# Moving the cross-tile part of the RMS-norm sum of squares from TensorE accumulation to VectorE adds, for the second norm of each layer, the first norm of layer 1 and the final norm

A Trainium2 kernel in raw Bass, reviewed for correctness before it was run.

## The reference

~~~python
import math
import jax, jax.numpy as jnp
from jax import lax
import numpy as np
D_MODEL = 1024
BATCH = 1
SEQ = 256
DEPTH = 2
MIX_WIDTH = D_MODEL
GROUP_WIDTH = MIX_WIDTH // 4
HEAD_DIM = 64
H_A = GROUP_WIDTH // HEAD_DIM
H_IDX = 4
D_IDX = 64
TOPK_MAX = 256
H_B = GROUP_WIDTH // HEAD_DIM
MLA_Q_RANK = 256
MLA_KV_RANK = 128
MLA_NOPE = 64
MLA_ROPE = 32
MLA_V = 64
ROPE_THETA = 10000.0
H_C = GROUP_WIDTH // HEAD_DIM
S5_GROUP_CH = 16
S5_GROUPS = GROUP_WIDTH // S5_GROUP_CH
S5_STATE = 64
REL_BUCKETS = 32
REL_MAX_DIST = 128
PEER_HEADS = 8
PEER_KEYS = 128
PEER_N = PEER_KEYS * PEER_KEYS
PEER_DKEY = 256
PEER_TOPK = 16
PEER_CHUNK = 128
Q_BLOCK = 128
EPS = 1e-6
IN_SIZES = (H_A * HEAD_DIM, H_A * HEAD_DIM, H_A * HEAD_DIM,
            H_IDX * D_IDX, D_IDX, H_IDX,
            MLA_Q_RANK, MLA_KV_RANK, MLA_ROPE,
            H_C * HEAD_DIM, H_C * HEAD_DIM, H_C * HEAD_DIM, H_C,
            GROUP_WIDTH)
IN_WIDTH = sum(IN_SIZES)
kernel_name = "hybrid_dsa_mla_fox_s5_peer_block"
def rmsnorm(x, g):
    xf = x.astype(jnp.float32)
    y = xf * lax.rsqrt(jnp.mean(xf * xf, axis=-1, keepdims=True) + EPS)
    return (y * g.astype(jnp.float32)).astype(x.dtype)
def rel_bucket(n):
    max_exact = REL_BUCKETS // 2
    n = jnp.maximum(n, 0)
    nf = jnp.maximum(n, 1).astype(jnp.float32)
    log_ratio = jnp.log(nf / max_exact) / math.log(REL_MAX_DIST / max_exact)
    large = max_exact + (log_ratio * (REL_BUCKETS - max_exact)).astype(jnp.int32)
    return jnp.where(n < max_exact, n, jnp.minimum(large, REL_BUCKETS - 1))
def rope(x, pos):
    half = x.shape[-1] // 2
    freqs = ROPE_THETA ** (-jnp.arange(half, dtype=jnp.float32) / half)
    ang = pos.astype(jnp.float32)[..., None] * freqs
    cos, sin = jnp.cos(ang)[:, :, None, :], jnp.sin(ang)[:, :, None, :]
    x1, x2 = x[..., :half], x[..., half:]
    return jnp.concatenate([x1 * cos - x2 * sin, x1 * sin + x2 * cos], axis=-1).astype(x.dtype)
def blocked_causal_attention(q, k, v, scale, bias_fn=None):
    S = q.shape[1]
    outs = []
    for i in range(S // Q_BLOCK):
        q0, q1 = i * Q_BLOCK, (i + 1) * Q_BLOCK
        logits = jnp.einsum('bqhd,bkhd->bhqk', q[:, q0:q1], k[:, :q1]).astype(jnp.float32) * scale
        if bias_fn is not None:
            logits = logits + bias_fn(q0, q1)
        causal = (q0 + jnp.arange(Q_BLOCK))[:, None] >= jnp.arange(q1)[None, :]
        logits = jnp.where(causal, logits, -jnp.inf)
        p = jax.nn.softmax(logits, axis=-1).astype(v.dtype)
        outs.append(jnp.einsum('bhqk,bkhd->bqhd', p, v[:, :q1]))
    return jnp.concatenate(outs, axis=1)
def dsa_attention(q, k, v, q_idx, k_idx, w_idx, positions, rel_bias):
    S = q.shape[1]
    topk = min(TOPK_MAX, S // 4)
    scale = HEAD_DIM ** -0.5
    gather = jax.vmap(lambda table, idx: table[idx])
    outs = []
    for i in range(S // Q_BLOCK):
        q0, q1 = i * Q_BLOCK, (i + 1) * Q_BLOCK
        kk = min(topk, q1)
        tq = q0 + jnp.arange(Q_BLOCK)
        causal = tq[:, None] >= jnp.arange(q1)[None, :]
        dots = jnp.einsum('bqhd,bkd->bqhk', q_idx[:, q0:q1], k_idx[:, :q1])
        score = jnp.einsum('bqh,bqhk->bqk', w_idx[:, q0:q1], jax.nn.relu(dots)).astype(jnp.float32)
        score = jnp.where(causal, score, -jnp.inf)
        _, sel = lax.top_k(score, kk)
        valid = sel <= tq[None, :, None]
        k_sel = gather(k, sel)
        v_sel = gather(v, sel)
        dist = positions[:, q0:q1, None] - gather(positions, sel)
        bias = jnp.swapaxes(rel_bias[rel_bucket(dist)], -1, -2)
        logits = (jnp.einsum('bqhd,bqkhd->bqhk', q[:, q0:q1], k_sel).astype(jnp.float32) * scale
                  + bias.astype(jnp.float32))
        logits = jnp.where(valid[:, :, None, :], logits, -jnp.inf)
        p = jax.nn.softmax(logits, axis=-1).astype(v.dtype)
        outs.append(jnp.einsum('bqhk,bqkhd->bqhd', p, v_sel))
    return jnp.concatenate(outs, axis=1)
def mla_attention(cq, ckv, kr, q_norm_g, kv_norm_g, w_uq, w_ukv, positions):
    B, S, _ = cq.shape
    q = (rmsnorm(cq, q_norm_g) @ w_uq).reshape(B, S, H_B, MLA_NOPE + MLA_ROPE)
    kv = (rmsnorm(ckv, kv_norm_g) @ w_ukv).reshape(B, S, H_B, MLA_NOPE + MLA_V)
    q = jnp.concatenate([q[..., :MLA_NOPE], rope(q[..., MLA_NOPE:], positions)], axis=-1)
    k_rope = jnp.broadcast_to(rope(kr[:, :, None, :], positions), (B, S, H_B, MLA_ROPE))
    k = jnp.concatenate([kv[..., :MLA_NOPE], k_rope], axis=-1)
    v = kv[..., MLA_NOPE:]
    return blocked_causal_attention(q, k, v, (MLA_NOPE + MLA_ROPE) ** -0.5)
def forgetting_attention(q, k, v, f_logit, b_f):
    log_f = jax.nn.log_sigmoid(f_logit.astype(jnp.float32) + b_f.astype(jnp.float32))
    cum = jnp.swapaxes(jnp.cumsum(log_f, axis=1), 1, 2)
    def bias_fn(q0, q1):
        return cum[:, :, q0:q1, None] - cum[:, :, None, :q1]
    return blocked_causal_attention(q, k, v, HEAD_DIM ** -0.5, bias_fn)
def _complex_scan_combine(e1, e2):
    a1r, a1i, b1r, b1i = e1
    a2r, a2i, b2r, b2i = e2
    return (a2r * a1r - a2i * a1i,
            a2r * a1i + a2i * a1r,
            a2r * b1r - a2i * b1i + b2r,
            a2r * b1i + a2i * b1r + b2i)
def s5_layer(u, A_re, A_im, log_dt, B_re, B_im, C_re, C_im, D, w_glu, b_glu):
    Bsz, S, _ = u.shape
    f32 = jnp.float32
    u32 = u.astype(f32)
    ug = u32.reshape(Bsz, S, S5_GROUPS, S5_GROUP_CH)
    lam_re, lam_im = A_re.astype(f32), A_im.astype(f32)
    dt = jnp.exp(log_dt.astype(f32))[:, None]
    mag = jnp.exp(lam_re * dt)
    a_re, a_im = mag * jnp.cos(lam_im * dt), mag * jnp.sin(lam_im * dt)
    den = lam_re * lam_re + lam_im * lam_im
    coef_re = ((a_re - 1.0) * lam_re + a_im * lam_im) / den
    coef_im = (a_im * lam_re - (a_re - 1.0) * lam_im) / den
    Br, Bi = B_re.astype(f32), B_im.astype(f32)
    bb_re = coef_re[..., None] * Br - coef_im[..., None] * Bi
    bb_im = coef_re[..., None] * Bi + coef_im[..., None] * Br
    bu_re = jnp.einsum('bsgh,gph->bsgp', ug, bb_re)
    bu_im = jnp.einsum('bsgh,gph->bsgp', ug, bb_im)
    elems = (jnp.broadcast_to(a_re, bu_re.shape), jnp.broadcast_to(a_im, bu_im.shape), bu_re, bu_im)
    _, _, x_re, x_im = lax.associative_scan(_complex_scan_combine, elems, axis=1)
    y = (jnp.einsum('bsgp,ghp->bsgh', x_re, C_re.astype(f32))
         - jnp.einsum('bsgp,ghp->bsgh', x_im, C_im.astype(f32)))
    y = y.reshape(Bsz, S, GROUP_WIDTH) + D.astype(f32) * u32
    g = jax.nn.gelu(y)
    out = g * jax.nn.sigmoid(g @ w_glu.astype(f32) + b_glu.astype(f32))
    return out.astype(u.dtype)
def hybrid_mixer(h, positions, rel_bias, w_in, mla_q_norm_g, mla_kv_norm_g, mla_w_uq, mla_w_ukv,
                 fox_b_f, s5_A_re, s5_A_im, s5_log_dt, s5_B_re, s5_B_im, s5_C_re, s5_C_im, s5_D,
                 s5_w_glu, s5_b_glu, group_norm_g, w_out):
    B, S, _ = h.shape
    proj = h @ w_in
    cuts = [int(v) for v in np.cumsum(IN_SIZES)[:-1]]
    (a_q, a_k, a_v, i_q, i_k, i_w, b_cq, b_ckv, b_kr,
     c_q, c_k, c_v, c_f, d_u) = jnp.split(proj, cuts, axis=-1)
    def heads(t, n):
        return t.reshape(B, S, n, -1)
    y_a = dsa_attention(heads(a_q, H_A), heads(a_k, H_A), heads(a_v, H_A),
                        heads(i_q, H_IDX), i_k, i_w, positions, rel_bias)
    y_b = mla_attention(b_cq, b_ckv, b_kr, mla_q_norm_g, mla_kv_norm_g, mla_w_uq, mla_w_ukv, positions)
    y_c = forgetting_attention(heads(c_q, H_C), heads(c_k, H_C), heads(c_v, H_C), c_f, fox_b_f)
    y_d = s5_layer(d_u, s5_A_re, s5_A_im, s5_log_dt, s5_B_re, s5_B_im, s5_C_re, s5_C_im, s5_D,
                   s5_w_glu, s5_b_glu)
    groups = jnp.stack([y_a.reshape(B, S, GROUP_WIDTH), y_b.reshape(B, S, GROUP_WIDTH),
                        y_c.reshape(B, S, GROUP_WIDTH), y_d], axis=2)
    groups = rmsnorm(groups, group_norm_g.reshape(4, GROUP_WIDTH))
    return groups.reshape(B, S, MIX_WIDTH) @ w_out
def peer_ffn(h, w_q, sk1, sk2, u_tab, v_tab):
    B, S, Dm = h.shape
    t = h.reshape(-1, Dm)
    T = t.shape[0]
    q = (t @ w_q).reshape(T, PEER_HEADS, 2, PEER_DKEY // 2)
    s1 = jnp.einsum('thd,kd->thk', q[:, :, 0], sk1).astype(jnp.float32)
    s2 = jnp.einsum('thd,kd->thk', q[:, :, 1], sk2).astype(jnp.float32)
    v1, i1 = lax.top_k(s1, PEER_TOPK)
    v2, i2 = lax.top_k(s2, PEER_TOPK)
    cand = (v1[..., :, None] + v2[..., None, :]).reshape(T, PEER_HEADS, PEER_TOPK * PEER_TOPK)
    vc, ic = lax.top_k(cand, PEER_TOPK)
    expert = (jnp.take_along_axis(i1, ic // PEER_TOPK, axis=-1) * PEER_KEYS
              + jnp.take_along_axis(i2, ic % PEER_TOPK, axis=-1))
    gate = jax.nn.softmax(vc, axis=-1)
    def chunk(args):
        tc, ec, gc = args
        a = jnp.einsum('td,thkd->thk', tc, u_tab[ec]).astype(jnp.float32)
        w = (gc * jax.nn.gelu(a)).astype(tc.dtype)
        return jnp.einsum('thk,thkd->td', w, v_tab[ec])
    n_chunks = T // PEER_CHUNK
    y = lax.map(chunk, (t.reshape(n_chunks, PEER_CHUNK, Dm),
                        expert.reshape(n_chunks, PEER_CHUNK, PEER_HEADS, PEER_TOPK),
                        gate.reshape(n_chunks, PEER_CHUNK, PEER_HEADS, PEER_TOPK)))
    return y.reshape(B, S, Dm)
def setup_inputs(seed: int = 0) -> dict:
    key = jax.random.key(seed)
    keys = jax.random.split(key, 40)
    counter = [0]
    f32 = jnp.float32
    def nk():
        k = keys[counter[0]]
        counter[0] += 1
        return k
    def nrm(shape, scale):
        return jax.random.normal(nk(), shape, f32) * scale
    def gain(shape):
        return 1.0 + nrm(shape, 0.05)
    L = DEPTH
    x = nrm((BATCH, SEQ, D_MODEL), 1.0)
    c = nrm((BATCH, D_MODEL), 1.0)
    offs = jax.random.randint(nk(), (BATCH, 1), 0, 1024, dtype=jnp.int32)
    positions = offs + jnp.arange(SEQ, dtype=jnp.int32)[None, :]
    rel_bias = nrm((REL_BUCKETS, H_A), 0.5)
    ada_w = nrm((L, D_MODEL, 6 * D_MODEL), 0.5 * D_MODEL ** -0.5)
    ada_b = nrm((L, 6 * D_MODEL), 0.01)
    norm1_g = gain((L, D_MODEL))
    w_in = nrm((L, D_MODEL, IN_WIDTH), D_MODEL ** -0.5)
    mla_q_norm_g = gain((L, MLA_Q_RANK))
    mla_kv_norm_g = gain((L, MLA_KV_RANK))
    mla_w_uq = nrm((L, MLA_Q_RANK, H_B * (MLA_NOPE + MLA_ROPE)), MLA_Q_RANK ** -0.5)
    mla_w_ukv = nrm((L, MLA_KV_RANK, H_B * (MLA_NOPE + MLA_V)), MLA_KV_RANK ** -0.5)
    fox_b_f = jax.random.uniform(nk(), (L, H_C), f32, 1.0, 4.0)
    s5_A_re = -0.5 + nrm((L, S5_GROUPS, S5_STATE), 0.01)
    s5_A_im = jnp.pi * jnp.arange(S5_STATE, dtype=f32) + nrm((L, S5_GROUPS, S5_STATE), 0.01)
    s5_log_dt = jax.random.uniform(nk(), (L, S5_GROUPS), f32, math.log(1e-3), math.log(1e-1))
    s5_B_re = nrm((L, S5_GROUPS, S5_STATE, S5_GROUP_CH), S5_GROUP_CH ** -0.5)
    s5_B_im = nrm((L, S5_GROUPS, S5_STATE, S5_GROUP_CH), S5_GROUP_CH ** -0.5)
    s5_C_re = nrm((L, S5_GROUPS, S5_GROUP_CH, S5_STATE), S5_STATE ** -0.5)
    s5_C_im = nrm((L, S5_GROUPS, S5_GROUP_CH, S5_STATE), S5_STATE ** -0.5)
    s5_D = nrm((L, GROUP_WIDTH), 1.0)
    s5_w_glu = nrm((L, GROUP_WIDTH, GROUP_WIDTH), GROUP_WIDTH ** -0.5)
    s5_b_glu = nrm((L, GROUP_WIDTH), 0.01)
    group_norm_g = gain((L, MIX_WIDTH))
    w_out = nrm((L, MIX_WIDTH, D_MODEL), MIX_WIDTH ** -0.5)
    norm2_g = gain((L, D_MODEL))
    peer_w_q = nrm((L, D_MODEL, PEER_HEADS * PEER_DKEY), D_MODEL ** -0.5)
    peer_subkeys1 = nrm((L, PEER_KEYS, PEER_DKEY // 2), (PEER_DKEY // 2) ** -0.5)
    peer_subkeys2 = nrm((L, PEER_KEYS, PEER_DKEY // 2), (PEER_DKEY // 2) ** -0.5)
    peer_u = nrm((L, PEER_N, D_MODEL), D_MODEL ** -0.5)
    peer_v = nrm((L, PEER_N, D_MODEL), 1.0)
    final_g = gain((D_MODEL,))
    return {"x": x, "c": c, "positions": positions, "rel_bias": rel_bias,
            "ada_w": ada_w, "ada_b": ada_b, "norm1_g": norm1_g, "w_in": w_in,
            "mla_q_norm_g": mla_q_norm_g, "mla_kv_norm_g": mla_kv_norm_g,
            "mla_w_uq": mla_w_uq, "mla_w_ukv": mla_w_ukv, "fox_b_f": fox_b_f,
            "s5_A_re": s5_A_re, "s5_A_im": s5_A_im, "s5_log_dt": s5_log_dt,
            "s5_B_re": s5_B_re, "s5_B_im": s5_B_im, "s5_C_re": s5_C_re, "s5_C_im": s5_C_im,
            "s5_D": s5_D, "s5_w_glu": s5_w_glu, "s5_b_glu": s5_b_glu,
            "group_norm_g": group_norm_g, "w_out": w_out, "norm2_g": norm2_g,
            "peer_w_q": peer_w_q, "peer_subkeys1": peer_subkeys1, "peer_subkeys2": peer_subkeys2,
            "peer_u": peer_u, "peer_v": peer_v, "final_g": final_g}
def reference(x, c, positions, rel_bias, ada_w, ada_b, norm1_g, w_in, mla_q_norm_g, mla_kv_norm_g,
              mla_w_uq, mla_w_ukv, fox_b_f, s5_A_re, s5_A_im, s5_log_dt, s5_B_re, s5_B_im,
              s5_C_re, s5_C_im, s5_D, s5_w_glu, s5_b_glu, group_norm_g, w_out, norm2_g,
              peer_w_q, peer_subkeys1, peer_subkeys2, peer_u, peer_v, final_g):
    for l in range(DEPTH):
        mod = jax.nn.silu(c) @ ada_w[l] + ada_b[l]
        sh1, sc1, g1, sh2, sc2, g2 = jnp.split(mod[:, None, :], 6, axis=-1)
        h = rmsnorm(x, norm1_g[l]) * (1.0 + sc1) + sh1
        x = x + g1 * hybrid_mixer(h, positions, rel_bias, w_in[l], mla_q_norm_g[l], mla_kv_norm_g[l],
                                  mla_w_uq[l], mla_w_ukv[l], fox_b_f[l], s5_A_re[l], s5_A_im[l],
                                  s5_log_dt[l], s5_B_re[l], s5_B_im[l], s5_C_re[l], s5_C_im[l],
                                  s5_D[l], s5_w_glu[l], s5_b_glu[l], group_norm_g[l], w_out[l])
        h = rmsnorm(x, norm2_g[l]) * (1.0 + sc2) + sh2
        x = x + g2 * peer_ffn(h, peer_w_q[l], peer_subkeys1[l], peer_subkeys2[l], peer_u[l], peer_v[l])
    return rmsnorm(x, final_g)
_drawn_inputs = setup_inputs
def setup_inputs(seed=0):
    import zlib
    import numpy as np
    out = dict(_drawn_inputs(seed))
    spreads = {}
    factors = {'mla_q_norm_g': 2.748, 's5_A_re': 8.0, 's5_b_glu': 5.42}
    for name, (base, spread) in spreads.items():
        noise = np.random.default_rng([zlib.crc32(name.encode()), seed]).standard_normal(out[name].shape)
        drawn = base * np.exp(spread * noise) if base else spread * noise
        out[name] = __import__('jax').numpy.asarray(drawn.astype(out[name].dtype))
    for name, factor in factors.items():
        out[name] = (out[name] * factor).astype(out[name].dtype)
    return out
~~~

## The kernel before

This version passed the check below.

Parts that the change does not touch are left out, as marked.

~~~python
from contextlib import ExitStack
import numpy as np
import concourse.bass as bass
from concourse import mybir
F32 = mybir.dt.float32
F32R = mybir.dt.float32r
I32 = mybir.dt.int32
U32 = mybir.dt.uint32
ALU = mybir.AluOpType
ACT = mybir.ActivationFunctionType
AX_X = mybir.AxisListType.X
P = 128
DEPTH = 2
D = 1024
KT = D // P
T = 256
TT = T // P
GW = 256
HEADS = 4
HD = 64
KV_RANK = 128
NOPE = 64
ROPE = 32
EPS = 1e-6
TOPK = 64
BUCKETS = 32
MAX_DIST = 128
NS5 = 8
C5 = 32
PH = 8
PK = 16
KEYS = 128
BIG = 1.0e30
TAKEN = -3.0e38
BLOCK = KT * P
RING = 4
SPLIT = 4
IN_NAMES = ["a_q", "a_k", "a_v", "i_q", "i_k", "i_w", "b_cq", "b_ckv", "b_kr", "c_q", "c_k", "c_v", "c_f", "d_u"]
IN_SIZES = [GW, GW, GW, HEADS * HD, HD, HEADS, GW, KV_RANK, ROPE, GW, GW, GW, HEADS, GW]
IN_AT = dict(zip(IN_NAMES, [(int(e - s), int(e)) for e, s in zip(np.cumsum(IN_SIZES), IN_SIZES)]))
PERM = [0, 2, 1, 3]
MIX_BLOCKS = ["du0", "du1", "aq0", "B0", "ik", "iq0", "B1", "iq1", "fq0", "fk0", "fk1", "fq1", "fv0", "fv1",
              "ckv", "cq0", "aq1", "cq1", "ak0", "av0", "av1", "ak1", "kr", "UQ", "UKV"]
ADA = 6 * KT
PQ = 2 * PH
MIX = len(MIX_BLOCKS) + KT
LAYER_BLOCKS = MIX + PQ + 2 * KEYS
N_MAIN = ADA + DEPTH * LAYER_BLOCKS
N_BLOCKS = N_MAIN + (DEPTH - 1) * ADA
ADA_TURNS = (0, 2, 4, 6, 9, 11, 13, 15)
EARLY = PQ + KEYS + SPLIT
LATE_PAIRS = T // 8
FIRST_LATE = KEYS - 2 * LATE_PAIRS
POOL_LOWS = PQ + FIRST_LATE + SPLIT
DVE_LOWS = EARLY - POOL_LOWS
QUADS = T // 4
LATE = KEYS - SPLIT
REGIONS = [("ss1", "act")]
# ... lines 59 to 68 left out
N_REG = len(REGIONS)
REG_POS = {n: i for i, (n, _) in enumerate(REGIONS)}
PER_TAKER = {w: sum(t == w for _, t in REGIONS) for w in ("act", "dve")}
# ... lines 72 to 81 left out
CONST_AT, N_CONST = columns([("ident", P), ("ones", P), ("iota", P),
                             ("freq", 3), ("phase", 3), ("mul", 3), ("thr", BUCKETS - 1), ("neghalf", TT)])
MIXC_AT, N_MIXC = columns([("utri", TT * T), ("causal", P + T), ("time", T)])
SMALL_AT, N_SMALL = columns([("n1g", KT), ("n2g", KT), ("adab", ADA), ("qg", 2), ("kvg", 1), ("gng", KT), ("lre", NS5),
                             ("lim", NS5), ("ldt", NS5), ("D", 2), ("bglu", 2), ("iwcf", KT * 8), ("bf", HEADS),
                             ("sk1", P), ("sk2", P)])
VEC_AT, N_VEC = columns([("c", KT), ("fg", KT), ("rel", BUCKETS * HEADS)])
INV2PI = float(np.float32(1 / (2 * np.pi)))
TWOPI = 6.283185
PI = 3.1415925
MAGIC = 12582912.0
# ... lines 93 to 124 left out
def build(nc, stream, s5w, consts, mixc, small, vec, pos, x_in, out):
    with ExitStack() as ctx:
        def sb(name, shape, dt=F32):
            return ctx.enter_context(nc.sbuf_tensor(name, shape, dt))
        def sem(name):
            return ctx.enter_context(nc.semaphore(name))
        base = (nc.sbuf_base + 31) // 32 * 32
        ctx.enter_context(nc.sbuf_tensor("slab", [P, 20480], F32))
        def at_byte(name, at, shape, dt=F32):
            return nc.alloc_sbuf_tensor_at(name, [P] + shape, dt, offset=base + at, align_bytes=32)
        KB = 1024
# ... lines 136 to 139 left out
        KM = at_byte("KM", 26 * KB, [N_MIXC])
# ... lines 141 to 160 left out
        K = sb("K", [P, N_CONST])
        S = sb("S", [P, DEPTH, N_SMALL])
        V = sb("V", [P, N_VEC])
# ... lines 164 to 269 left out
        FIRST = BUCKETS - 1 - 4 * (ADA // KT)
# ... lines 271 to 277 left out
        def small_of(l, name):
            return S[:, l, SMALL_AT[name][0]:SMALL_AT[name][1]]
        ident, ones, iota = const("ident"), const("ones"), const("iota")
        utri = const("utri").rearrange("p (j t) -> p j t", j=TT)
        causal = const("causal")
        bank = ctx.enter_context(nc.psum_tensor("bank", [P, 8, 512], F32))
        def region(p):
            return bank[:, p % 2, 0:T]
        def pair(w):
            return bank[:, 2 + 2 * w:4 + 2 * w, :].rearrange("p b c -> p (b c)")
        def turned(w):
            return pair(w).rearrange("p (q j t) -> p q j t", q=HEADS, j=TT)
        const_in, small_in, vec_in, pos_in, x_loaded = (sem(n) for n in ("const_in", "small_in", "vec_in", "pos_in", "x_loaded"))
        slot_filled = [sem(f"slot_filled{i}") for i in range(RING)]
        block_used = sem("block_used")
        s5w_in = sem("s5w_in")
        silu_ready = sem("silu_ready")
        region_filled, act_taken, dve_taken = sem("region_filled"), sem("act_taken"), sem("dve_taken")
        sq_ready, xr_ready, h_ready = sem("sq_ready"), sem("xr_ready"), sem("h_ready")
        rope_arg, rope_sin, rope_ready = sem("rope_arg"), sem("rope_sin"), sem("rope_ready")
        s5_exp, s5_lr, s5_mag, trig_arg, trig_ready, trig_arg2 = (sem(n) for n in ("s5_exp", "s5_lr", "s5_mag", "trig_arg", "trig_ready", "trig_arg2"))
        scanned, im_ready = sem("scanned"), sem("im_ready")
        bu_ready, bu_taken, re_ready = sem("bu_ready"), sem("bu_taken"), sem("re_ready")
        g5_ready, sq5_ready, s5_out = sem("g5_ready"), sem("sq5_ready"), sem("s5_out")
        sqB_ready, latent_ready = sem("sqB_ready"), sem("latent_ready")
        f_abs, f_exp, f_log, logf_ready, cb_ready, mc_ready = (sem(n) for n in ("f_abs", "f_exp", "f_log", "logf_ready", "cb_ready", "mc_ready"))
        dots_ready, relu_ready = sem("dots_ready"), sem("relu_ready")
        logits_ready, logits_taken, max_ready, probs_ready = (sem(n) for n in ("logits_ready", "logits_taken", "max_ready", "probs_ready"))
        pt_ready, pt_taken, pv_done, pv_taken = sem("pt_ready"), sem("pt_taken"), sem("pv_done"), sem("pv_taken")
        yss_ready, yrs_ready, yn_ready = sem("yss_ready"), sem("yrs_ready"), sem("yn_ready")
        kr_ready = sem("kr_ready")
        gate_max, gate_exp, picked, pick_ready = sem("gate_max"), sem("gate_exp"), sem("picked"), sem("pick_ready")
        a_ready, gelu_done = sem("a_ready"), sem("gelu_done")
        hot_ready, g_ready, w_ready, late_done = sem("hot_ready"), sem("g_ready"), sem("w_ready"), sem("late_done")
        hot_step, column_ready = sem("hot_step"), sem("column_ready")
        x_done, y_copied, y_turned = sem("x_done"), sem("y_copied"), sem("y_turned")
        out_ready, out_stored = sem("out_ready"), sem("out_stored")
        dve_step, act_step, zero_ready = sem("dve_step"), sem("act_step"), sem("zero_ready")
# ... lines 316 to 323 left out
        spill = nc.dram_tensor("spill", (P, HEADS * (P + T) + 3 * T), F32).ap()
# ... lines 325 to 330 left out
        def _(sp):
# ... lines 332 to 351 left out
            segment(RING, ADA, ada_used, 0)
            for l in range(DEPTH):
                segment(mix_at(l) + RING, MIX, block_used, l * MIX)
                segment(early_at(l) + RING, POOL_LOWS, lo_ready, l * POOL_LOWS)
# ... lines 356 to 399 left out
        def _(act):
            steps = [0]
            def link(ins):
                steps[0] += 1
                ins.then_inc(act_step, 1)
                act.wait_ge(act_step, steps[0])
            def take(l, name):
                p = l * N_REG + REG_POS[name]
                act.wait_ge(region_filled, p + 1)
                return region(p)
            def copy(l, name, dst, scale=1.0):
# ... lines 411 to 414 left out
            def squares(ready, l):
                for m in range(KT):
                    if ready is x_done:
                        act.wait_ge(x_done, l * KT + m + 1)
                    nc.scalar.activation(sq[:, m, :], xT[:, m, :], ACT.Square).then_inc(sq_ready, 1)
            act.wait_ge(vec_in, 16)
            act.wait_ge(zero_ready, 1)
# ... lines 422 to 440 left out
            for q in range(HEADS):
                at = VEC_AT["rel"][0] + PERM[q]
                nc.scalar.activation(t5[:, q, :], bank[:, 2 + q, 0:P + T], ACT.Identity, bias=V[:, at:at + 1]).then_inc(t5_ready, 1)
            for l in range(DEPTH):
                act.wait_ge(small_in, 16)
# ... lines 446 to 558 left out
                for m in range(KT):
                    act.wait_ge(dve_taken, taken_count(l, f"out{m}")[1])
                    nc.scalar.activation(sq[:, m, :], xT[:, m, :], ACT.Square).then_inc(sq_ready, 1)
                e0 = early_at(l)
                if l == 0:
# ... lines 564 to 617 left out
                for p in range(LATE_PAIRS):
# ... lines 619 to 631 left out
                    if n < T:
                        ins = nc.scalar.activation(g3[:, a0:a0 + 2, n:T], both[:, :, n:T], ACT.Gelu_apprx_tanh)
                    ins.then_inc(gelu_done, 1)
                act.wait_ge(w_done, l + 1)
                late = e0 + EARLY
# ... lines 637 to 647 left out
                for c in range(2):
                    nc.scalar.activation(y_rows[:, 1, c * 512:c * 512 + 512], bank[:, 6 + c, :], ACT.Copy).then_inc(y_copied, 1)
            squares(x_done, DEPTH - 1)
            act.wait_ge(region_filled, DEPTH * N_REG + 1)
            nc.scalar.activation(rstd, bank[:, 0, 0:T], ACT.Sqrt, bias=epst[:, 0:1], scale=1.0 / D).then_inc(act_taken, 1)
        @block.vector
        def _(dve):
            v = nc.vector
            steps = [0]
            def link(ins):
                steps[0] += 1
                ins.then_inc(dve_step, 1)
                dve.wait_ge(dve_step, steps[0])
            def take(l, name):
                p = l * N_REG + REG_POS[name]
                dve.wait_ge(region_filled, p + 1)
                return region(p)
            v.memset(epst, EPS).then_inc(zero_ready, 1)
# ... lines 666 to 703 left out
            with dve.Fori(0, ADA // KT, 1) as i:
                for k in range(KT):
# ... lines 706 to 709 left out
                    else:
                        ins = v.scalar_tensor_tensor(acc, ring[:, k % RING, :], siluc[:, k:k + 1], acc, ALU.mult, ALU.add)
                    ins.then_inc(ada_used, 1)
                    if k < 4:
                        dve.wait_ge(bucket_added, i * 4 + (FIRST - 3 + k))
# ... lines 715 to 723 left out
            for l in range(DEPTH):
# ... lines 725 to 728 left out
                def normed(l, which):
                    dve.wait_ge(act_taken, taken_count(l, which)[1])
                    link(v.reciprocal(rstd, rstd))
                    for k in range(KT):
                        v.tensor_tensor(sq[:, k, :], xT[:, k, :], rstd, ALU.mult).then_inc(xr_ready, 1)
                if l:
                    dve.wait_ge(mixc_in, 16 * (l + 1))
# ... lines 736 to 878 left out
                def outputs(n):
# ... lines 880 to 885 left out
                    if n >= 2:
                        dve.wait_ge(region_filled, l * N_REG + REG_POS[f"yt{n - 2}"] + 1)
                    v.tensor_tensor(y3, bank[:, 6 + i, 0:GW].rearrange("p (h d) -> p h d", h=HEADS),
                                    rs[:, 4 * i:4 * i + 4].unsqueeze(2).broadcast_to([P, HEADS, HD]), ALU.mult)\
# ... lines 890 to 949 left out
                for i in range(2):
                    v.scalar_tensor_tensor(y5[:, i, :], du[:, i, :], sm("D")[:, i:i + 1], take(l, f"y5_{i}"), ALU.mult, ALU.add)\
                        .then_inc(dve_taken, 1)
                outputs(3)
                maxima(5)
                dve.wait_ge(act_taken, taken_count(l, "glu1")[1])
                link(v.tensor_tensor(o5, g5, sg5, ALU.mult))
                v.tensor_tensor(sg5, o5, o5, ALU.mult).then_inc(sq5_ready, 1)
                scaled(3)
                outputs(4)
                scaled(4)
                dve.wait_ge(act_taken, taken_count(l, "ss5")[1])
                link(v.reciprocal(rstd, rstd))
                for i in range(2):
                    last = v.scalar_tensor_tensor(ynT[:, 6 + i, :], o5[:, i, :], sm("gng")[:, 6 + i:7 + i], rstd, ALU.mult, ALU.mult)
                last.then_inc(s5_out, 1)
                outputs(5)
                scaled(5)
                for m in range(KT):
                    v.scalar_tensor_tensor(xT[:, m, :], take(l, f"out{m}"), mod2[:, l, 2 * KT + m:2 * KT + m + 1], xT[:, m, :],
                                           ALU.mult, ALU.add).then_inc(dve_taken, 1)
                dve.wait_ge(dve_taken, taken_count(l, f"out{KT - 1}")[1])
                normed(l, "ss2")
                for k in range(KT):
                    dve.wait_ge(h_ready, 2 * KT * l + KT + k + 1)
                    link(v.tensor_copy(h_hi[:, k, :], sq[:, k, :]))
                    v.tensor_tensor(h_lo[:, k, :], sq[:, k, :], h_hi[:, k, :].bitcast(F32), ALU.subtract).then_inc(h_split, 1)
                dve.wait_ge(h_split, (l + 1) * KT)
                for i in range(TT):
                    for h in range(PH):
                        if i == 0:
                            dve.wait_ge(act_taken, taken_count(l, f"sc{h}_1")[1])
                        for w in range(2):
                            s = scores[:, i * PH + h, w * P:w * P + P]
                            vv, ii = vals[:, h, w, :], idxu[:, h, w, :]
                            link(v.max(vv[:, 0:8], s))
                            v.max_index(ii[:, 0:8], vv[:, 0:8], s)
                            link(v.match_replace(wk[:, 0:P], vv[:, 0:8], s, TAKEN))
                            link(v.max(vv[:, 8:16], wk[:, 0:P]))
                            link(v.max_index(ii[:, 8:16], vv[:, 8:16], wk[:, 0:P]))
# ... lines 990 to 1068 left out
                def ada_step(i, k):
                    dve.wait_ge(ada_filled[k % 2], i * (16 * KT // 2) + 16 * (k // 2 + 1))
                    b = ada_ring[:, k % 2, :]
                    if k == 0:
                        dve.wait_ge(ada_columns, i + (l + 1) * (ADA // KT))
                        ins = v.tensor_scalar(ada_acc[:, :], b, siluc[:, 0:1], None, ALU.mult)
                    else:
                        dve.wait_ge(ada_used, i * KT + ((l + 1) * ADA + k))
                        ins = v.scalar_tensor_tensor(ada_acc[:, :], b, siluc[:, k:k + 1], ada_acc[:, :], ALU.mult, ALU.add)
                    ins.then_inc(ada_used, 1)
                if l + 1 < DEPTH:
                    with dve.Fori(0, ADA // KT, 1) as i:
                        for j in range(20):
                            low(i, 20, j)
                            if j - 2 in ADA_TURNS:
                                ada_step(i, ADA_TURNS.index(j - 2))
                    for j in range(120, LATE):
                        low(0, 0, j)
                    add_biases(l + 1, 0)
                else:
                    with dve.Fori(0, LATE // SPLIT, 1) as i:
                        for j in range(SPLIT):
                            low(i, SPLIT, j)
                dve.wait_ge(v_used, (l + 1) * KEYS)
                for c in range(2):
                    v.tensor_copy(y_rows[:, 0, c * 512:c * 512 + 512], bank[:, 4 + c, :]).then_inc(y_copied, 1)
                for m in range(KT):
                    dve.wait_ge(y_turned, l * KT + m + 1)
                    v.scalar_tensor_tensor(xT[:, m, :], bank[:, m, 0:T],
                                           mod2[:, l, 5 * KT + m:5 * KT + m + 1], xT[:, m, :], ALU.mult, ALU.add).then_inc(x_done, 1)
                dve.wait_ge(x_done, (l + 1) * KT)
            dve.wait_ge(act_taken, DEPTH * PER_TAKER["act"] + 1)
            link(v.reciprocal(rstd, rstd))
            f0 = VEC_AT["fg"][0]
            for m in range(KT):
                last = v.scalar_tensor_tensor(hT[:, m, :], xT[:, m, :], V[:, f0 + m:f0 + m + 1], rstd, ALU.mult, ALU.mult)
            last.then_inc(out_ready, 1)
        @block.tensor
        def _(pe):
            mm = nc.tensor.matmul
            n_block = [0]
            to_free = [0]
            def free_block(first):
                if to_free[0]:
                    first.then_inc(block_used, to_free[0])
                    to_free[0] = 0
            n_block[0] = ADA
            def load():
                n = n_block[0]
                n_block[0] += 1
                pe.wait_ge(slot_filled[n % RING], 16 * (n // RING + 1))
                return ring[:, n % RING, :].rearrange("p (k c) -> p k c", k=KT)
            def free_region(l, name):
                p = l * N_REG + REG_POS[name]
                if p >= 2:
                    w, c = taken_count((p - 2) // N_REG, REGIONS[(p - 2) % N_REG][0])
                    pe.wait_ge(act_taken if w == "act" else dve_taken, c)
                return region(p)
            def project(l, name, rhs, cols=slice(0, P), rows=slice(0, P)):
                b = load()
                r = free_region(l, name)
                for k in range(KT):
                    last = mm(r[:, :], b[:, k, :], rhs[:, k, :], start=(k == 0), stop=(k == KT - 1))
                return last
            def sums_of(l, name, src, n, squares=None):
                r = free_region(l, name)
                for k in range(n):
                    if squares is not None:
                        pe.wait_ge(sq_ready, squares + k + 1)
                    last = mm(r, ones, src[:, k, :], start=(k == 0), stop=(k == n - 1))
                    if k == 0 and n > 1:
                        free_block(last)
                last.then_inc(region_filled, 1)
            def keep_running(n):
                for _ in range(n):
                    mm(bank[:, 6, 0:P], ident, ones, start=True, stop=True)
            def ada_sums(b, i, acc):
                for m in range(KT):
                    last = mm(bank[:, b, bass.ds(i * KT + m, 1)], acc[:, m * P:m * P + P], ones[:, 0:1], start=True, stop=True)
                last.then_inc(ada_columns, 1)
            pe.wait_ge(const_in, 16)
            def add_bucket(b, slot, j):
                pe.wait_ge(ge_ready, b + 1)
                pe.wait_ge(diag_ready, b + 1)
                for q in range(HEADS):
                    for part in range(2):
                        last = mm(bank[:, 2 + q, 0:P + T], diag[:, j, q, part, :], ge[:, slot, :],
                                  start=isinstance(b, int) and b + part == 0, stop=False, skip_group_check=True)
                last.then_inc(bucket_added, 1)
            for b in range(FIRST):
                add_bucket(b, b, b % 2)
            with pe.Fori(0, ADA // KT, 1) as i:
                for k in range(4):
                    add_bucket(i * 4 + (FIRST + k), k, (FIRST + k) % 2)
            for i in range(ADA // KT):
                pe.wait_ge(ada_used, i * KT + KT)
                acc = g(ACC0 + i * BLOCK, BLOCK)
                ada_sums(7, i, acc)
            pe.wait_ge(zero_ready, 1)
            for l in range(DEPTH):
                if l:
                    pe.wait_ge(x_done, l * KT)
                    n_block[0] = mix_at(l)
                pe.wait_ge(const_in, 16)
                sums_of(l, "ss1", sq, KT, 2 * KT * l)
                keep_running(30)
                pe.wait_ge(h_ready, 2 * KT * l + KT)
                def transposed(name):
                    b = load()
                    r = free_region(l, name)
                    for k in range(KT):
                        last = mm(r, b[:, k, :], hT[:, k, :], start=(k == 0), stop=(k == KT - 1))
                        if k == 0:
                            free_block(last)
                    last.then_inc(region_filled, 1)
                    to_free[0] += 1
                def by_rows(name):
                    b = load()
                    r = free_region(l, name)
                    for i in range(TT):
                        for k in range(KT):
                            last = mm(r[:, i * P:i * P + P], hT[:, k, i * P:i * P + P], b[:, k, :], start=(k == 0), stop=(k == KT - 1))
                            if k == 0:
                                free_block(last)
                    last.then_inc(region_filled, 1)
                    to_free[0] += 1
                def s5_inputs(m):
# ... lines 1196 to 1199 left out
                    for part in range(2):
                        for j in range(4):
                            last = mm(pair(part)[:, j * T:j * T + T], b[:, 4 * part + j, :], du[:, m, :], start=True, stop=True)
                            if j == 0:
                                free_block(last)
                    last.then_inc(bu_ready, 1)
                    to_free[0] += 1
                def head_logits(w, i, q_of, k_of):
                    n = (i + 1) * P
                    for q in range(HEADS):
                        h = PERM[q]
                        last = mm(pair(w)[:, q * T:q * T + n], q_of(h)[:, i * P:i * P + P], k_of(h)[:, 0:n], start=True, stop=True)
                    return last
                def half(t, h):
                    lo = (h % 2) * HD
                    return t[lo:lo + HD]
                def index_weights():
                    r = free_region(l, "iwcf")
                    w8 = small_of(l, "iwcf").rearrange("p (k c) -> p k c", k=KT)
                    pe.wait_ge(small_in, 16)
                    for i in range(TT):
                        for k in range(KT):
                            last = mm(r[:, i * 8:i * 8 + 8], hT[:, k, i * P:i * P + P], w8[:, k, :], start=(k == 0), stop=(k == KT - 1))
                    last.then_inc(region_filled, 1)
                def index_dots():
                    pe.wait_ge(bu_taken, 2 * (l + 1))
# ... lines 1226 to 1228 left out
                def forget_sums():
# ... lines 1230 to 1232 left out
                    for i in range(TT):
                        for j in range(i + 1):
                            last = mm(r[:, i * HEADS:i * HEADS + HEADS], utri[:, j, i * P:i * P + P], lg[:, j, :], start=(j == 0), stop=(j == i))
                    last.then_inc(region_filled, 1)
                def forget_columns():
                    pe.wait_ge(relu_ready, TT * (l + 1))
# ... lines 1239 to 1246 left out
                def latent_queries():
# ... lines 1248 to 1250 left out
                    for h in range(HEADS):
                        r = free_region(l, f"qB{h}")
                        for k in range(2):
                            last = mm(r, wq[:, k, h, :], cqn[:, k, :], start=(k == 0), stop=(k == 1))
                            if k == 0:
                                free_block(last)
                        last.then_inc(region_filled, 1)
                    to_free[0] += 1
                def latent_keys():
                    b = load()
                    wkv = b.rearrange("p k c -> p (k c)")
                    for h in range(HEADS):
                        r = free_region(l, f"kB{h}")
                        mm(r[0:NOPE], wkv[:, h * NOPE:h * NOPE + NOPE], ckvn, start=True, stop=True).then_inc(region_filled, 1)
                    return wkv
                def latent_values(wkv):
                    for i in range(TT):
                        r = free_region(l, f"vB{i}")
                        mm(r, ckvn[:, i * P:i * P + P], wkv[:, GW:2 * GW], start=True, stop=True).then_inc(region_filled, 1)
                    to_free[0] += 1
                def s5_outputs():
                    pe.wait_ge(re_ready, l + 1)
                    pe.wait_ge(im_ready, l + 1)
                    for m in range(2):
                        r = free_region(l, f"y5_{m}")
                        for j in range(4):
                            jj = 4 * m + j
                            for c, (w, x5) in enumerate(((csre, vre), (csim, vim))):
                                last = mm(r[C5 * j:C5 * j + C5], w[:, jj, :], x5[:, jj * T:jj * T + T], start=(c == 0), stop=(c == 1))
                        last.then_inc(region_filled, 1)
                def s5_gates():
                    pe.wait_ge(g5_ready, 2 * (l + 1))
                    for m in range(2):
                        r = free_region(l, f"glu{m}")
                        for k in range(2):
                            last = mm(r, wglu[:, k, m * P:m * P + P], g5[:, k, :], start=(k == 0), stop=(k == 1))
                        last.then_inc(region_filled, 1)
                def logits(n):
                    grp, i = n // 2, n % 2
# ... lines 1290 to 1329 left out
                def turn(n):
# ... lines 1331 to 1333 left out
                    for k in range(2):
                        last = nc.tensor.transpose(r[:, k * P:k * P + P], yrow[:, n % 2, k * P:k * P + P], ident)
                    last.then_inc(region_filled, 1)
                for n in ("du0", "du1", "aq0"):
                    transposed(n)
# ... lines 1339 to 1384 left out
                pe.wait_ge(sq5_ready, l + 1)
                sums_of(l, "ss5", sg5, 2)
                turned_probs(5)
                turn(3)
                turn(4)
                weighted(5)
                order = (6, 7, 4, 5, 0, 1, 2, 3)
                for m in range(KT):
                    b = load()
                    if m == 0:
                        pe.wait_ge(s5_out, l + 1)
                        pe.wait_ge(act_taken, taken_count(l, "yt4")[1])
                        r = region(l * N_REG + REG_POS["out0"])
                    else:
                        r = free_region(l, f"out{m}")
                    for j, k in enumerate(order):
                        if m == 0 and j == 6:
                            turn(5)
                            pe.wait_ge(act_taken, taken_count(l, "yt5")[1])
                        last = mm(r, b[:, k, :], ynT[:, k, :], start=(j == 0), stop=(j == KT - 1))
                        if j == 0:
                            free_block(last)
                    last.then_inc(region_filled, 1)
                    to_free[0] += 1
                sums_of(l, "ss2", sq, KT, 2 * KT * l + KT)
                keep_running(36)
                sk = [small_of(l, "sk1"), small_of(l, "sk2")]
                def exact(dst, hi, lo, x_hi, x_lo, start, stop, group=True):
                    mm(dst, hi, x_hi, start=start, stop=False, skip_group_check=not group)
                    mm(dst, hi, x_lo, start=False, stop=False, skip_group_check=not group)
                    return mm(dst, lo, x_hi, start=False, stop=stop, skip_group_check=not group)
                def times_h(dst, s, first=False):
                    hi, lo = [t[:, s, :].rearrange("p (k c) -> p k c", k=KT) for t in (split_hi, split_lo)]
                    for k in range(KT):
                        if first:
                            pe.wait_ge(h_split, l * KT + k + 1)
                        last = exact(dst, hi[:, k, :], lo[:, k, :], h_hi[:, k, :], h_lo[:, k, :], k == 0, k == KT - 1)
                    return last
                def keys(h):
                    pe.wait_ge(act_taken, taken_count(l, f"pq{h}_1")[1])
                    for i in range(TT):
                        r = free_region(l, f"sc{h}_{i}")
                        for w in range(2):
                            last = mm(r[:, w * P:w * P + P], qT[:, 2 * (h % 2) + w, i * P:i * P + P], sk[w], start=True, stop=True)
                        last.then_inc(region_filled, 1)
                for h in range(PH + 1):
                    for w in range(2):
                        if h < PH:
                            pe.wait_ge(lo_ready, l * POOL_LOWS + 2 * h + w + 1)
                            times_h(free_region(l, f"pq{h}_{w}"), (2 * h + w) % SPLIT, first=(h + w == 0)).then_inc(region_filled, 1)
                    if h:
                        keys(h - 1)
                pe.wait_ge(act_taken, taken_count(l, f"sc{PH - 1}_1")[1])
                pairs = KEYS // 2 * l
                def expert_rows(i, first_turn, js=range(8)):
                    for j in js:
                        pe.wait_ge(lo_ready, i * 8 + (l * POOL_LOWS + PQ + j + 1))
                        if j % 2 == 0 and not first_turn:
                            pe.wait_ge(gelu_done, i * 4 + (pairs + j // 2 - 3))
                        last = times_h(bank[:, j // 2, (j % 2) * T:(j % 2) * T + T], (PQ + j) % SPLIT)
                        if j % 2:
                            last.then_inc(a_ready, 1)
                expert_rows(0, True)
                with pe.Fori(1, 7, 1) as i:
                    expert_rows(i, False)
# ... lines 1450 to 1452 left out
                for i in range(TT):
                    for r3 in range(3):
                        last = nc.tensor.transpose(bank[:, 6 + i, r3 * P:r3 * P + P], res[:, i, r3, :], ident)
                last.then_inc(turned_picks, 1)
                expert_rows(7, False, range(4, 8))
                q0 = QUADS * l
                def gate_grids(i, q, first_turn):
# ... lines 1460 to 1463 left out
                    for t in range(4):
                        last = mm(bank[:, 4 + q % 4, t * P:t * P + P], hotB[q % 2][:, t, :], hotA[q % 2][:, t, :], start=True, stop=True)
                    last.then_inc(g_ready, 1)
                def late_rows(i, first_turn):
                    for j in range(8):
                        gate_grids(i, j, first_turn)
                        if first_turn and j < SPLIT:
                            pe.wait_ge(lo_ready, l * POOL_LOWS + PQ + FIRST_LATE + j + 1)
                        else:
                            pe.wait_ge(late_lo, i * 8 + (l * DVE_LOWS + j - SPLIT + 1))
                        if j % 2 == 0:
                            pe.wait_ge(gelu_done, i * 4 + (pairs + FIRST_LATE // 2 + j // 2 - 3))
                        last = times_h(bank[:, j // 2, (j % 2) * T:(j % 2) * T + T], (PQ + j) % SPLIT)
                        if j % 2:
                            last.then_inc(a_ready, 1)
                late_rows(0, True)
                with pe.Fori(1, QUADS // 8, 1) as i:
                    late_rows(i, False)
                pe.wait_ge(w_done, l + 1)
                pe.wait_ge(late_lo, (l + 1) * DVE_LOWS)
                for b4 in range(4):
                    mm(bank[:, 4 + b4, :], zeros[:, :], xT[:, 0:2, :], start=True, stop=False, skip_group_check=True)
                def output_rows(i, n, a0):
                    for j in range(n):
                        s = (a0 + j) % SPLIT
                        pe.wait_ge(v_ready, i * n + (l * KEYS + a0 + j + 1))
                        for r in range(TT):
                            for half_w, half_v in ((w_hi, split_hi), (w_hi, split_lo), (w_lo, split_hi)):
                                for c in range(2):
                                    last = mm(bank[:, 4 + 2 * r + c, :], half_w[:, s, r * P:r * P + P],
                                              half_v[:, s, c * 512:c * 512 + 512], start=False, stop=False, skip_group_check=True)
                        last.then_inc(v_used, 1)
                if l + 1 < DEPTH:
                    with pe.Fori(0, ADA // KT, 1) as i:
                        output_rows(i, 20, 0)
                        pe.wait_ge(ada_used, i * KT + ((l + 1) * ADA + KT))
                        ada_sums(0, i, ada_acc)
                    output_rows(0, 8, 120)
                else:
                    with pe.Fori(0, KEYS // SPLIT, 1) as i:
                        output_rows(i, SPLIT, 0)
                pe.wait_ge(y_copied, 2 * TT * (l + 1))
                for m in range(KT):
                    for r in range(TT):
                        last = nc.tensor.transpose(bank[:, m, r * P:r * P + P],
                                                   y_rows[:, r, m * P:m * P + P], ident)
                    last.then_inc(y_turned, 1)
            w, c = taken_count(DEPTH - 1, REGIONS[-1][0])
            pe.wait_ge(act_taken, c)
            for k in range(KT):
                pe.wait_ge(sq_ready, 2 * KT * DEPTH + k + 1)
                last = mm(bank[:, 0, 0:T], ones, sq[:, k, :], start=(k == 0), stop=(k == KT - 1))
            last.then_inc(region_filled, 1)
def column_block(w):
    return w.reshape(KT, P, P).transpose(1, 0, 2).reshape(P, BLOCK)
def swapped(w):
    return np.concatenate([w[:, ROPE // 2:], w[:, :ROPE // 2]], axis=1)
def layer_blocks(i, l, dst):
    n = 0
    w_in = i["w_in"][l]
    def cols(name):
        return w_in[:, IN_AT[name][0]:IN_AT[name][1]]
    kr = cols("b_kr")
    wide = {"du": cols("d_u"), "iq": cols("i_q"), "aq": cols("a_q"), "ak": cols("a_k"), "av": cols("a_v"),
            "cq": cols("b_cq"), "fq": cols("c_q"), "fk": cols("c_k"), "fv": cols("c_v")}
    for name in MIX_BLOCKS:
        if name == "ik":
            b = column_block(np.concatenate([cols("i_k"), cols("i_k")], axis=1))
        elif name == "ckv":
            b = column_block(cols("b_ckv"))
        elif name == "kr":
# ... lines 1535 to 1547 left out
        elif name == "UKV":
            w = i["mla_w_ukv"][l].reshape(KV_RANK, HEADS, 2, HD).transpose(0, 2, 1, 3).reshape(KV_RANK, 2 * GW)
            b = np.concatenate([w, np.zeros((P, BLOCK - 2 * GW), np.float32)], axis=1)
        else:
            k = int(name[2])
            b = column_block(wide[name[:2]][:, k * P:k * P + P])
# ... lines 1554 to 1597 left out
def kernel(**inputs):
# ... lines 1599 to 1618 left out
    args = [nc.dram_tensor(n, a.shape, mybir.dt.from_np(a.dtype), kind="ExternalInput").ap() for n, a in arrays.items()]
    args.append(nc.dram_tensor("y_out", (P, KT, T), F32, kind="ExternalOutput").ap())
# ... lines 1621 to 1625 left out
~~~

## The change

The sum of squares for each norm took eight accumulating TensorE matmuls against `ones`, which sat on the path just before the norm. VectorE now adds the eight square tiles into `sq[:, 0, :]` as ScalarE produces them, interleaved with the residual updates. TensorE then needs a single matmul against `ones` to reduce over partitions and broadcast. A new semaphore, `sq_summed`, tells TensorE when the folded tile is ready; the first norm of layer 0 keeps the old path.

~~~diff
--- before.py
+++ after.py
@@ -293,8 +293,9 @@
         s5w_in = sem("s5w_in")
         silu_ready = sem("silu_ready")
         region_filled, act_taken, dve_taken = sem("region_filled"), sem("act_taken"), sem("dve_taken")
         sq_ready, xr_ready, h_ready = sem("sq_ready"), sem("xr_ready"), sem("h_ready")
+        sq_summed = sem("sq_summed")
         rope_arg, rope_sin, rope_ready = sem("rope_arg"), sem("rope_sin"), sem("rope_ready")
         s5_exp, s5_lr, s5_mag, trig_arg, trig_ready, trig_arg2 = (sem(n) for n in ("s5_exp", "s5_lr", "s5_mag", "trig_arg", "trig_ready", "trig_arg2"))
         scanned, im_ready = sem("scanned"), sem("im_ready")
         bu_ready, bu_taken, re_ready = sem("bu_ready"), sem("bu_taken"), sem("re_ready")
@@ -964,11 +965,22 @@
                     last = v.scalar_tensor_tensor(ynT[:, 6 + i, :], o5[:, i, :], sm("gng")[:, 6 + i:7 + i], rstd, ALU.mult, ALU.mult)
                 last.then_inc(s5_out, 1)
                 outputs(5)
                 scaled(5)
+                def add_square(n, m):
+                    dve.wait_ge(sq_ready, KT * (n + 1) + m + 1)
+                    if m:
+                        ins = v.tensor_tensor(sq[:, 0, :], sq[:, 0, :], sq[:, m, :], ALU.add)
+                        if m < KT - 1:
+                            link(ins)
+                        else:
+                            ins.then_inc(sq_summed, 1)
                 for m in range(KT):
                     v.scalar_tensor_tensor(xT[:, m, :], take(l, f"out{m}"), mod2[:, l, 2 * KT + m:2 * KT + m + 1], xT[:, m, :],
                                            ALU.mult, ALU.add).then_inc(dve_taken, 1)
+                    if m:
+                        add_square(2 * l, m - 1)
+                add_square(2 * l, KT - 1)
                 dve.wait_ge(dve_taken, taken_count(l, f"out{KT - 1}")[1])
                 normed(l, "ss2")
                 for k in range(KT):
                     dve.wait_ge(h_ready, 2 * KT * l + KT + k + 1)
@@ -1095,8 +1107,11 @@
                 for m in range(KT):
                     dve.wait_ge(y_turned, l * KT + m + 1)
                     v.scalar_tensor_tensor(xT[:, m, :], bank[:, m, 0:T],
                                            mod2[:, l, 5 * KT + m:5 * KT + m + 1], xT[:, m, :], ALU.mult, ALU.add).then_inc(x_done, 1)
+                    if m:
+                        add_square(2 * l + 1, m - 1)
+                add_square(2 * l + 1, KT - 1)
                 dve.wait_ge(x_done, (l + 1) * KT)
             dve.wait_ge(act_taken, DEPTH * PER_TAKER["act"] + 1)
             link(v.reciprocal(rstd, rstd))
             f0 = VEC_AT["fg"][0]
@@ -1138,8 +1153,11 @@
                     last = mm(r, ones, src[:, k, :], start=(k == 0), stop=(k == n - 1))
                     if k == 0 and n > 1:
                         free_block(last)
                 last.then_inc(region_filled, 1)
+            def sum_of_squares(n, r):
+                pe.wait_ge(sq_summed, n)
+                mm(r, ones, sq[:, 0, :], start=True, stop=True).then_inc(region_filled, 1)
             def keep_running(n):
                 for _ in range(n):
                     mm(bank[:, 6, 0:P], ident, ones, start=True, stop=True)
             def ada_sums(b, i, acc):
@@ -1169,9 +1187,12 @@
                 if l:
                     pe.wait_ge(x_done, l * KT)
                     n_block[0] = mix_at(l)
                 pe.wait_ge(const_in, 16)
-                sums_of(l, "ss1", sq, KT, 2 * KT * l)
+                if l:
+                    sum_of_squares(2 * l, free_region(l, "ss1"))
+                else:
+                    sums_of(l, "ss1", sq, KT, 0)
                 keep_running(30)
                 pe.wait_ge(h_ready, 2 * KT * l + KT)
                 def transposed(name):
                     b = load()
@@ -1405,9 +1426,9 @@
                         if j == 0:
                             free_block(last)
                     last.then_inc(region_filled, 1)
                     to_free[0] += 1
-                sums_of(l, "ss2", sq, KT, 2 * KT * l + KT)
+                sum_of_squares(2 * l + 1, free_region(l, "ss2"))
                 keep_running(36)
                 sk = [small_of(l, "sk1"), small_of(l, "sk2")]
                 def exact(dst, hi, lo, x_hi, x_lo, start, stop, group=True):
                     mm(dst, hi, x_hi, start=start, stop=False, skip_group_check=not group)
@@ -1509,12 +1530,9 @@
                                                    y_rows[:, r, m * P:m * P + P], ident)
                     last.then_inc(y_turned, 1)
             w, c = taken_count(DEPTH - 1, REGIONS[-1][0])
             pe.wait_ge(act_taken, c)
-            for k in range(KT):
-                pe.wait_ge(sq_ready, 2 * KT * DEPTH + k + 1)
-                last = mm(bank[:, 0, 0:T], ones, sq[:, k, :], start=(k == 0), stop=(k == KT - 1))
-            last.then_inc(region_filled, 1)
+            sum_of_squares(2 * DEPTH, bank[:, 0, 0:T])
 def column_block(w):
     return w.reshape(KT, P, P).transpose(1, 0, 2).reshape(P, BLOCK)
 def swapped(w):
     return np.concatenate([w[:, ROPE // 2:], w[:, :ROPE // 2]], axis=1)
~~~

## The check

The check is the build for the chip, then a run in the instruction-level simulator with its race detector on. The run must end, and the outputs must be finite and agree with the reference within bounds. The ways it can end:

A. it passes
B. a data race: two accesses to the same memory (SBUF, PSUM or DRAM) that nothing orders, a PSUM bank conflict among them
C. a semaphore race: a wait that different increments can meet, or an increment or clear that is not ordered with a wait and can change what the wait sees
D. deadlock or hang: instructions wait on each other for ever, whether the build finds the cycle, the simulator stops, or the run times out
E. NaN or inf turns up in an output or on the way
F. wrong values: finite, but they differ from the reference by more than the check allows
G. a read of memory that was never written or still holds another tile's data, or an access out of bounds
H. the build refuses the kernel: no space, an operand or instruction that the hardware rules do not allow, or a check of the builder such as low-precision accumulation
I. the chip stops the program with an error

## The review, before the run

**Square tiles, ScalarE to VectorE.** ScalarE is the only engine that increments `sq_ready`, eight per norm. `add_square(n, m)` waits for `KT * (n + 1) + m + 1`. The first norm of layer 0 supplies 1 to 8. For n = 0 the waits are 9 to 16, for n = 1 they are 17 to 24, for n = 2 they are 25 to 32, and for n = 3 they are 33 to 40. These match the old TensorE thresholds `2 * KT * l + KT + k + 1`, `2 * KT * l + k + 1` for layer 1, and `2 * KT * DEPTH + k + 1`. Safe.

**The in-place running sum.** Adds m = 1 to 6 go through `link`, so each add sees the previous write of `sq[:, 0, :]`. The add at m = 7 increments `sq_summed` instead. The calls lie outside every `Fori`, so the Python step count stays right. Safe.

**`sq_summed`.** One increment per norm, from VectorE only. TensorE waits for 1 and 3 (second norms), 2 (first norm of layer 1) and 4 (final norm). Safe.

**Reuse of `sq`.** `normed` overwrites the tiles only after `act_taken` for `ss1` or `ss2`. That follows the TensorE matmul, which follows `sq_summed`. ScalarE's next squares follow later `dve_taken` or `x_done` counts. Safe.

**Cycle through the interleaved waits.** After updating tile m, VectorE waits for the square of tile m − 1. That needs only `dve_taken` of `out{m-1}`, which is already issued. `out{m+1}` needs the region of `out{m-1}`, also already taken. No cycle. The `x_done` loop has the same shape.

**Numerics and shape.** Eight fp32 tiles are summed elementwise, then reduced by one fp32 matmul with `start=True, stop=True` into a [128, 256] region, half a bank. Only the order of summation changes.

**Ring slots, `block_used`.** This is the place that deserves the least trust. A weight block is not released by its own last matmul. The code does `to_free[0] += 1`, and the increment is attached to the first matmul of a later group through `free_block`. The removed call `sums_of(l, "ss2", sq, KT, ...)` had this second duty: `if k == 0 and n > 1: free_block(last)`. In the output projection, each `out{m}` releases its predecessor, so after `out7` one release is pending. It used to ride on the first matmul of `ss2`. `sum_of_squares` never calls `free_block`.

No visible code picks it up in time. `keep_running`, `exact`, `times_h`, `keys` and `expert_rows` do not call it. The next caller is `transposed("du0")` of layer 1, and layer 1 has none after its own `out7`.

In numbers for layer 0: MIX = 25 + 8 = 33, and `block_used` stops at 32. The SP queue runs `segment(mix_at(l) + RING, MIX, block_used, l * MIX)`. The body of `segment` is not shown. Its arguments imply that transfer j overwrites the slot of mix block j and waits for `l * MIX + j + 1`. The last transfer, j = 32, needs 33. It carries early block 3, because mix + 4 + 32 is early + 3 when the early blocks follow the 33 mix blocks.

The `lo_ready` segment stands behind it in the same program, so SP stops there. Early blocks 0, 1 and 2 are already loaded and can be split. For h = 1, w = 1 TensorE executes `pe.wait_ge(lo_ready, l * POOL_LOWS + 2 * h + w + 1)`, which needs 4. The fourth split needs the block that SP has not loaded. SP waits for TensorE's release, the splitter waits for SP, and TensorE waits for the splitter without ever reaching `du0`.

A hidden `free_block` would have to sit between `ss2` and that wait, but that stretch is shown in full. A hidden looser wait in `segment` would let a DMA overwrite a block TensorE may still be reading, and the version before passed under the race detector.

The failure comes in layer 0, before any output, and the accesses made up to there are ordered.

Chances: A 3%, B 1%, C 1%, D 93%, E 0.5%, F 0.5%, G 0.5%, H 0.3%, I 0.2%.

Forecast: D

## The result

The version deadlocked.

~~~text
DeadlockException: Deadlock detected!
simulate(): machine quiescent with 65 timeline(s) still parked — deadlock:
  core 0 I-1251: parked on SemWait { wait: SyncWait { sync_type: semaphore, id: 105, ant_name: Some("slot_filled0"), wait_mode: sem_ge_imm, wait_value: Some(352), wait_reg: None }, receive_overhead_ns: 8 }
  core 0 I-1253: parked on DeviceAcquire { device: Engine { engine: Activation, component: WAIT_STAGE }, role: OTHER, parts: DeviceParts { mask: 65535, mode: 0 } }
  core 0 I-1255: parked on DeviceAcquire { device: Engine { engine: Activation, component: WAIT_STAGE }, role: OTHER, parts: DeviceParts { mask: 65535, mode: 0 } }
  core 0 I-1257: parked on DeviceAcquire { device: Engine { engine: Activation, component: WAIT_STAGE }, role: OTHER, parts: DeviceParts { mask: 65535, mode: 0 } }
  core 0 I-1259: parked on DeviceAcquire { device: Engine { engine: Activation, component: WAIT_STAGE }, role: OTHER, parts: DeviceParts { mask: 65535, mode: 0 } }
  core 0 I-1261: parked on DeviceAcquire { device: Engine { engine: Activation, component: WAIT_STAGE }, role: OTHER, parts: DeviceParts { mask: 65535, mode: 0 } }
  core 0 I-1263: parked on DeviceAcquire { device: Engine { engine: Activation, component: WAIT_STAGE }, role: OTHER, parts: DeviceParts { mask: 65535, mode: 0 } }
  core 0 I-1265: parked on DeviceAcquire { device: Engine { engine: Activation, component: WAIT_STAGE }, role: OTHER, parts: DeviceParts { mask: 65535, mode: 0 } }
  core 0 I-1267: parked on DeviceAcquire { device: Engine { engine: Activation, component: WAIT_STAGE }, role: OTHER, parts: DeviceParts { mask: 65535, mode: 0 } }
  core 0 I-1275: parked on DeviceAcquire { device: Engine { engine: Activation, component: ISSUE_QUEUE }, role: OTHER, parts: DeviceParts { mask: 65535, mode: 0 } }
  core 0 I-194: parked on SemWait { wait: SyncWait { sync_type: semaphore, id: 109, ant_name: Some("block_used"), wait_mode: sem_ge_imm, wait_value: Some(33), wait_reg: None }, receive_overhead_ns: 0 }
  core 0 I-4138: parked on SemWait { wait: SyncWait { sync_type: semaphore, id: 113, ant_name: Some("act_taken"), wait_mode: sem_ge_imm, wait_value: Some(48), wait_reg: None }, receive_overhead_ns: 7 }
  core 0 I-4140: parked on DeviceAcquire { device: Engine { engine: DVE, component: WAIT_STAGE }, role: OTHER, parts: DeviceParts { mask: 65535, mode: 0 } }
  core 0 I-4141: parked on DeviceAcquire { device: Engine { engine: DVE, component: WAIT_STAGE }, role: OTHER, parts: DeviceParts { mask: 65535, mode: 
~~~

## The repair

A later version passed the same check. Against the failing version:

~~~diff
--- before.py
+++ after.py
@@ -1152,20 +1152,22 @@
                         pe.wait_ge(sq_ready, squares + k + 1)
                     last = mm(r, ones, src[:, k, :], start=(k == 0), stop=(k == n - 1))
                     if k == 0 and n > 1:
                         free_block(last)
                 last.then_inc(region_filled, 1)
             def sum_of_squares(n, r):
                 pe.wait_ge(sq_summed, n)
                 mm(r, ones, sq[:, 0, :], start=True, stop=True).then_inc(region_filled, 1)
             def keep_running(n):
-                for _ in range(n):
-                    mm(bank[:, 6, 0:P], ident, ones, start=True, stop=True)
+                for k in range(n):
+                    last = mm(bank[:, 6, 0:P], ident, ones, start=True, stop=True)
+                    if k == 0:
+                        free_block(last)
             def ada_sums(b, i, acc):
                 for m in range(KT):
                     last = mm(bank[:, b, bass.ds(i * KT + m, 1)], acc[:, m * P:m * P + P], ones[:, 0:1], start=True, stop=True)
                 last.then_inc(ada_columns, 1)
             pe.wait_ge(const_in, 16)
             def add_bucket(b, slot, j):
                 pe.wait_ge(ge_ready, b + 1)
                 pe.wait_ge(diag_ready, b + 1)
                 for q in range(HEADS):
~~~

## Why

**The fault.** TensorE does not release a weight block with that block's own last matmul. After each block, the code runs `to_free[0] += 1`. The `block_used` increment is attached later, by `free_block`, to the first matmul of a following group. The deleted call `sums_of(l, "ss2", sq, KT, 2 * KT * l + KT)` was such a group, through `if k == 0 and n > 1:` and `free_block(last)`. Its replacement, `sum_of_squares(2 * l + 1, free_region(l, "ss2"))`, issues one matmul and never calls `free_block`.

**The count.** `MIX_BLOCKS` has 25 names, so `MIX` is 25 + 8 = 33. In the projection loop each of `out1` to `out7` releases its predecessor, and one release is still pending after `out7`. `block_used` therefore stays at 32 in layer 0. The message shows a wait on `block_used` for 33.

**Code order on TensorE.** The `out7` group comes first, then the new sum, `keep_running(36)`, and the `pq` loop. After those come the expert rows, the output rows, and only in layer 1 `transposed("du0")`, which is the next call of `free_block` in the code shown. In the `pq` loop, the wait `l * POOL_LOWS + 2 * h + w + 1` asks for 4 at h = 1, w = 1. So the pending release lies behind that wait in TensorE's own stream.

**Code order on SP.** `segment(mix_at(l) + RING, MIX, block_used, l * MIX)` comes before the `lo_ready` segment. Its last transfer needs 33 releases, so SP stops there.

**The block that is missing.** ScalarE, to go by the Activation entries that follow I-1251, is parked on `slot_filled0` at 352. 352 / 16 = 22, and by `16 * (n // RING + 1)` that is the 22nd fill of slot 0, block n = 84. `ADA` is 48, and 48 + 33 + 3 = 84, the fourth early block. The block it replaces is 80, which is 48 + 32, the block of `out7`. SP waits for TensorE's release, ScalarE waits for SP's block, and TensorE waits for the fourth split before it can reach the release. The remaining Activation entries in the message are queued behind I-1251.

**The repair.** `keep_running` now names its matmul `last` and calls `free_block(last)` when `k == 0`. `keep_running(36)` follows the new sum directly and comes before the `pq` loop. The pending release therefore fires ahead of the wait for 4 and `block_used` reaches 33. TensorE matmuls finish in program order, so the carrier finishes after the matmuls that read block 80, and the release is honest.

This cures the fault rather than silencing the check: no wait was loosened, and the version passed. The calls of `keep_running(30)` add nothing, because `to_free[0]` is zero there in both layers. Each changed line is part of the cure. The `sq_summed` handshake and the VectorE adds are unchanged in the passing version, so they were not the cause.

**Not settled.** The message is cut off before any TensorE entry, so its park at `lo_ready` 4 is inferred from code order; with ScalarE's code there omitted, a park just before it, on a region that ScalarE has not yet taken, is not ruled out. The body of `segment` and the splitting code are omitted. VectorE's wait for `act_taken` 48 fits the wait on `sc0_1`, since `keys(0)` comes after the blocked matmul, but the list of regions needed to derive 48 is omitted.

## On a chip

The chip would hang too: the missing increment is in the program itself, and the Trainium skill's page "Debugging Trainium Hangs" names unsatisfiable semaphore waits as a usual cause of a kernel hang, ending in an execution timeout. This rests on that page and the code; no chip run is shown.

## The review in hindsight

The review was right, in letter and in mechanism. The deciding step was asking what else the removed call did: "The removed call `sums_of(l, "ss2", sq, KT, ...)` had this second duty". It then listed the functions that run after `ss2`, as far as `expert_rows`, and found no `free_block` among them.

Its numbers match the message. It predicted a wait for 33 and named early block 3 as the one never loaded. `block_used` at 33 and `slot_filled0` at 352, which is block 84, say the same. It inferred the condition inside `segment` from its arguments and said so. It left the splitter unnamed; the message shows ScalarE as the engine waiting for that block. It also cleared the visible changes, the counts of `sq_ready` and `sq_summed` and the interleaved VectorE waits, and the repair left all of those in place. No flaw bears on the forecast.

## What to carry to other kernels

When a change deletes or replaces a call, list every semaphore increment the old call issued, including one that belongs to an earlier buffer and only rides on its instruction. Then find the next instruction that will carry that increment, and check that it finishes after the last read of the buffer it releases and that, in its own engine's stream, it comes before every wait that depends on it. Recount the releases against the last wait of the transfer queue: one missing increment is enough to stop a ring.
